# A change to a kernel

A Trainium2 kernel in raw Bass. Each change is traced through the code before it is run; then its result is given, and at the end why.

## The inputs

From the reference program:

~~~python
D_MODEL = 1024
BATCH = 1
SEQ = 512
DEPTH = 2
N_MIXERS = 2
HEAD_DIM_A = 64
DIL_GROUPS = ((128, 1), (512, 4), (2048, 16))
HEADS_PER_GROUP_A = 6
N_HEADS_A = HEADS_PER_GROUP_A * len(DIL_GROUPS)
WIDTH_A = N_HEADS_A * HEAD_DIM_A
N_BUCKETS = 32
T5_MAX_DISTANCE = 1024
N_HEADS_B = 16
QK_NOPE_DIM = 64
QK_ROPE_DIM = 32
V_HEAD_DIM = 64
Q_LORA_RANK = 256
KV_LORA_RANK = 128
WIDTH_B = N_HEADS_B * V_HEAD_DIM
IN_B = Q_LORA_RANK + KV_LORA_RANK + QK_ROPE_DIM + WIDTH_B
ROPE_THETA = 10000.0
Q_BLOCK = 128
DEPTH_A = (DEPTH + N_MIXERS - 1) // N_MIXERS
DEPTH_B = DEPTH // N_MIXERS
DEEPNORM_ALPHA = (2.0 * DEPTH) ** 0.25
DEEPNORM_BETA = (8.0 * DEPTH) ** -0.25
LN_EPS = 1e-5
RMS_EPS = 1e-6
NEG_INF = -1e30
N_META = 16
D_RNN = D_MODEL
LRU_HEADS = 16
LRU_HEAD_DIM = D_RNN // LRU_HEADS
CONV_A = 4
LRU_C = 8.0
D_CONV = D_MODEL
CONV_B = 3
N_GROUPS = 4
EXPERTS_PER_GROUP = 8
N_EXPERTS = N_GROUPS * EXPERTS_PER_GROUP
TOP_K = 2
D_EXPERT = D_MODEL // 2
BLK = 128
def setup_inputs(seed=0):
    out = dict(first_inputs(seed))
    for name, value in second_inputs(seed + 1).items():
        if name != "x":
            out[name + "_2"] = value
    return out
def setup_inputs(seed=0):
    import zlib
    import numpy as np
    out = dict(_drawn_inputs(seed))
    spreads = {}
    factors = {'c': 2.848,
     'rel_bias': 8.0,
     'ada_b': 8.0,
     'a_w_in': 4.845,
     'a_w_out': 6.33,
     'b_w_in': 2.958,
     'b_q_norm': 8.0,
     'b_w_uq': 8.0,
     'b_kv_norm': 8.0,
     'b_w_out': 2.967,
     'lru_conv_b_2': 3.353,
     'lru_b_a_2': 41.419,
     'lru_b_i_2': 21.352,
     'moe_b_group_2': 5.532,
     'moe_b_expert_2': 17.858}
    for name, (base, spread) in spreads.items():
        noise = np.random.default_rng([zlib.crc32(name.encode()), seed]).standard_normal(out[name].shape)
        drawn = base * np.exp(spread * noise) if base else spread * noise
        out[name] = __import__('jax').numpy.asarray(drawn.astype(out[name].dtype))
    for name, factor in factors.items():
        out[name] = (out[name] * factor).astype(out[name].dtype)
    return out
~~~

## The kernel

This version passes the check below. Parts that the changes do not touch are left out, as marked.

~~~python
from contextlib import ExitStack
import numpy as np
import concourse.bass as bass
from concourse import mybir
F32 = mybir.dt.float32
BF16 = mybir.dt.bfloat16
I32 = mybir.dt.int32
U32 = mybir.dt.uint32
ALU = mybir.AluOpType
ACT = mybir.ActivationFunctionType
AX = mybir.AxisListType
P = 128
D = 1024
DC = D // P
S = 512
NT = S // P
META = 16
TM = META + S
GROUPS = 3
HPG = 6
# ... lines 21 to 27 left out
NEG = -1e30
# ... lines 29 to 32 left out
SCALE_B = float(QW) ** -0.5
NE = 32
NG = 4
EPG = NE // NG
FE = 512
FC = FE // P
CAP = 64
HEAVY = 7
FIXED = 2
NBS = NE + HEAVY
# ... lines 43 to 49 stand in the diff
RING = 6
SLABS = 8
SLAB = 4096
# ... lines 53 to 58 left out
def constants():
    d = 255 - np.arange(2 * 256)
    sel = np.zeros((NB + 1, GROUPS, 512), np.float32)
    for g, dil in enumerate(DILS):
        step = dil // 4 if g == 2 else 1
# ... lines 64 to 104 left out
TURN = {k: n for n, k in enumerate(STREAM)}
def place_slabs():
    slot, use, prev, last, ring_at = [], [], [], {}, 0
    for n, (kind, l, _) in enumerate(STREAM):
# ... lines 109 to 143 left out
def routers_after(order, hold):
    after = [[order[i - 1]] if i else [] for i in range(len(order))]
    if hold:
        after[1:4] = [], [order[0]], [order[1], order[2]]
    return after
def with_router(out, l, order, hold=False):
# ... lines 150 to 156 stand in the diff
    for u in range(36):
        j += FILL_A.get(u, [])
    j += ["negmax2", "den2", "sgA_7", "sgA_8"]
# ... lines 160 to 171 left out
    j += with_router("outC", 0, (4, 0, 1, 2, 3), hold=True)
# ... lines 173 to 177 left out
for _i in range(10):
    FILL_A.setdefault(2 + 2 * _i, []).append(f"qkv1_{_i}")
    FILL_A.setdefault(26 + _i * 4 // 10, []).append(f"qkv2_{_i}")
# ... lines 181 to 199 left out
def build(nc, a, out):
    with ExitStack() as ctx:
        def sb(name, shape, dt=F32):
            return ctx.enter_context(nc.sbuf_tensor(name, shape, dt))
        def sem(name):
            return ctx.enter_context(nc.semaphore(name))
        ring = sb("ring", [P, RING * SLAB])
        arena = sb("arena", [P, 24576])
        lnp = sb("lnp", [P, 2, D])
        gate_b = sb("gate_b", [P, D])
        ident = sb("ident", [P, P])
        ones = sb("ones", [P, P])
        before = sb("before", [P, P], BF16)
        ones_h = sb("ones_h", [P, P], BF16)
# ... lines 214 to 220 left out
        expert_of = arena[:, 24528:24560]
        group_of = sb("group_of", [P, NE])
        negm = sb("negm", [P, GROUPS, NT, HPG])
# ... lines 224 to 226 left out
        slot_tok = arena[:, 23760:23760 + NBLK].bitcast(I32)
        half_id = arena[:, 23824:23824 + NBLK].bitcast(I32)
        pair_tok = arena[:, 23880:23880 + NPR].bitcast(I32)
# ... lines 230 to 235 stand in the diff
        ps = ctx.enter_context(nc.psum_tensor("ps", [P, 8, 512], F32))
        def at(o, n):
            return arena[:, o:o + n]
        X = at(0, 5 * D).rearrange("p (t d) -> p t d", d=D)
        HT = at(5120, DC * TM).rearrange("p (c t) -> p c t", t=TM)
        R0 = 9344
# ... lines 242 to 266 left out
        oT_b = HT[:, :, META:TM]
# ... lines 268 to 285 left out
        yo = [at(R0 + 7168 + 512 * i, 512) for i in range(2)]
        yin = [at(R0 + 2 * D * i, 2 * D).rearrange("p (k d) -> p k d", k=2) for i in range(5)]
        rw = at(R0 + 12288, 2 * DC * 36).rearrange("p (l c n) -> p l c n", l=2, c=DC)
        rb = at(R0 + 12864, 72).rearrange("p (l n) -> p l n", l=2)
# ... lines 290 to 297 stand in the diff
        g8 = at(RT + 880, 40).rearrange("p (t n) -> p t n", n=8)
        e8 = at(RT + 920, 40).rearrange("p (t n) -> p t n", n=8)
        gi8 = at(RT + 960, 40).bitcast(U32).rearrange("p (t n) -> p t n", n=8)
# ... lines 301 to 316 stand in the diff
        block_no = at(R0 + 15104, NBLK)
        assign_no = at(R0 + 15160, 10)
        part_no = at(R0 + 15170, 1)
        ovf = at(RT + 1250, NOVER + 1)
# ... lines 321 to 326 left out
        meta_x = X[:, 4, :]
# ... lines 328 to 340 left out
        consts_in, numbers_set, hot_ready = sem("consts_in"), sem("numbers_set"), sem("hot_ready")
# ... lines 342 to 353 left out
        factors_ready, yT_ready, silu_ready = sem("factors_ready"), sem("yT_ready"), sem("silu_ready")
# ... lines 355 to 361 left out
        route_ready = sem("route_ready")
        fac_in, fac_exp = sem("fac_in"), sem("fac_exp")
        s_ready, root_ready = sem("s_ready"), sem("root_ready")
# ... lines 365 to 371 stand in the diff
            sem(n) for n in ("gu_ready", "tanh_ready", "hs_ready", "tg_ready", "hb_ready", "y_ready", "yo_ready"))
        zg_ready, gate_done = sem("zg_ready"), sem("gate_done")
        yo_sent = [sem(f"yo_sent{i}") for i in range(2)]
# ... lines 375 to 385 left out
        def tokens(tile):
            return slice(0, META) if tile == 4 else slice(META + P * tile, META + P * (tile + 1))
        def rows_of(tile):
            return META if tile == 4 else P
        LN_TILES = [(l, t) for l, ts in ((0, range(4)), (1, range(4)), (2, (4, 0, 1, 2, 3)), (3, (4, 0, 1, 2, 3)),
                                         (4, range(4)), (5, range(4))) for t in ts]
        LN = {k: i for i, k in enumerate(LN_TILES)}
# ... lines 393 to 398 left out
        def taken(eng, name):
            eng.wait_ge(proj_free[JOB[name] % 2], JOB[name] // 2 + 1)
# ... lines 401 to 419 left out
        def done(eng, name):
            eng.wait_ge(proj_done, JOB[name] + 1)
# ... lines 422 to 425 left out
        def spread(ap, at_dim, n):
            dims = [list(x) for x in ap.ap]
            return bass.AP(ap.tensor, ap.offset, dims[:at_dim] + [[0, n]] + dims[at_dim:])
# ... lines 429 to 499 left out
        def _(sp):
# ... lines 501 to 505 left out
            def experts(l):
                chosen, first = {}, TURN[("expert", l, (0, 0))]
                for _, _, (at_, w) in expert_stream(l):
                    turn = TURN[("expert", l, (at_, w))]
                    if (at_, w) == (FIXED, 0):
                        sp.wait_ge(order_ready, l + 1)
# ... lines 512 to 525 left out
                o, base = ov[l], first + RING - 1
# ... lines 527 to 529 left out
                with sp.If(n_over > 0):
                    for j in range(NOVER):
                        with sp.If(n_over > j):
# ... lines 533 to 535 left out
                            for w in range(3):
                                sp.dma_start(expert_slab(base + w, w), expert_source(l, e, w)).then_inc(o["w"], 16)
# ... lines 538 to 556 left out
        def _(pe):
            count = [0]
            def begin(name, ahead=0):
                n = count[0] + ahead
                assert JOBS[n] == name, (JOBS[n], name)
                if n >= 2:
                    pe.wait_ge(proj_free[n % 2], n // 2)
                return ps[:, 2 * (n % 2), :], ps[:, 2 * (n % 2) + 1, :]
            def end(ins):
                ins.then_inc(proj_done, 1)
                count[0] += 1
            def product(dst, pairs):
                for i, (w, m) in enumerate(pairs):
                    ins = pe.matmul(dst, w, m, start=i == 0, stop=i == len(pairs) - 1)
                return ins
# ... lines 572 to 586 left out
            def out_and_turn(k, order, out_tile, router=None, early=(), hold=False):
                after = routers_after(order, hold)
# ... lines 589 to 600 left out
            def router(l):
                def tile(t):
                    n = TURNED[((3, 5)[l], t)]
                    for h in range(2):
                        pe.wait_ge(turn_copied[h], n + 1)
                    pe.wait_ge(rw_in, 16 * 8)
                    b0, _ = begin(f"router{l}_{t}")
                    end(product(b0[0:rows_of(t), 0:36], [(HT[:, k, tokens(t)], rw[:, l, k, :]) for k in range(DC)]))
# ... lines 609 to 641 left out
            def token_major(name, tile, y, parts, middle=None):
                n = len(parts)
                ks = range(n - 1 if name in started else 0, n)
                b0, b1 = started.pop(name) if name in started else begin(name)
                out_products(b0, 0, tile, y, parts, ks).then_inc(half_out, 1)
# ... lines 647 to 651 left out
            def modulation(l, s):
                acc = slab(TURN[("ada", l, s)])[:, 0:512]
                pe.wait_ge(mod_sum, 6 * l + s + 1)
                b0, _ = begin(f"mod{l}_{s}")
# ... lines 656 to 658 left out
            def gate_rows(l):
                pe.wait_ge(diag_ready, l + 1)
                b0, b1 = begin(f"gateb{l}")
# ... lines 662 to 665 left out
            b0, _ = begin("params")
            end(pe.transpose(b0[:, 0:NROWS], prow[0:NROWS, :], ident[0:NROWS, 0:NROWS]))
            b0, _ = begin("taps")
# ... lines 669 to 671 left out
            for g in range(3):
                b0, _ = begin(f"toep{g}")
                end(product(b0[0:HPG, :], [(relb[0:NB + 1, HPG * g:HPG * (g + 1)], bsel[0:NB + 1, g, :])]))
            def mod_product(i, ahead):
# ... lines 676 to 680 left out
                b0, b1 = begin(name, ahead)
# ... lines 682 to 704 left out
            def qkv(g, i):
# ... lines 706 to 714 left out
                else:
                    n = i - 6
                    b0, _ = begin(f"qkv{g}_{i}")
# ... lines 718 to 724 left out
            def rows_job(name):
                g = int(name[-1])
                pe.wait_ge(probs_ready, (24, 30, 36)[g])
                b0, _ = begin(name)
# ... lines 729 to 803 left out
            for c in range(9):
                b0, _ = begin(f"fac_{c}")
# ... lines 806 to 822 left out
            b0, _ = begin("rms0")
            end(product(b0, [(ones[:], sgB[:, 0, :]), (ones[:], sgB[:, 1, :])]))
            b0, _ = begin("rms1")
# ... lines 826 to 840 left out
            for t in range(NT):
                b0, b1 = begin(f"vB_{t}")
# ... lines 843 to 845 left out
            def qn_kn(h):
                b0, _ = begin(f"qn_{h}")
                end(product(b0[0:QW, :], [(wq[:, k, QW * h:QW * (h + 1)], latB[:, k, :]) for k in range(2)]))
                b0, _ = begin(f"kn_{h}")
# ... lines 850 to 908 left out
            def lru_gates(c):
                pe.wait_ge(bd_in[c % 2], 16 * 4 * (c // 2 + 1))
                pe.wait_ge(xc_ready, c + 1)
                for i, name in enumerate(("ra", "ri")):
                    b0, b1 = begin(f"{name}_{c}")
                    for h, b in enumerate((b0, b1)):
                        ins = pe.matmul(b[:, 0:264], wa_bd[:, c % 2, i, :], xcs[c % 2][:, 264 * h:264 * h + 264], start=True, stop=True)
                    end(ins)
# ... lines 917 to 932 left out
            out_and_turn(3, (4, 0, 1, 2, 3), lambda t, middle: token_major(f"outC_{t}", t, lambda k: yT[:, k, tokens(t)], parts_c, middle),
                         router(0), hold=True)
            def route(l):
                tiles = range(5 if l == 0 else 4)
                pe.wait_ge(onehot_ready, l + 1)
                b0, _ = begin(f"ranks{l}")
# ... lines 939 to 950 stand in the diff
                    o = P * (c % 4)
                    ins = pe.transpose(ps[:, c // 4, o:o + n], rows[0:n, c:D:DC], ident[0:n, 0:n])
                return ins
            def wide(w, j, rows_t, bank_):
                for k in range(DC):
                    for i in range(2):
                        ins = pe.matmul(ps[CAP * i:CAP * (i + 1), bank_, 256 * j:256 * (j + 1)], rows_t[:, k, :],
                                        w[:, k, 256 * i:256 * (i + 1)], start=k == 0, stop=k == DC - 1)
                return ins
            def turn_hidden(src, bank_):
                for c in range(2):
                    ins = pe.transpose(ps[:, bank_, P * c:P * (c + 1)], src[:, c:256:2], ident[:])
                return ins
            def down(w, hidden, bank_):
                for k in range(FC):
                    for i in range(2):
                        o = D * (k % 2) + 512 * i
                        ins = pe.matmul(ps[CAP * i:CAP * (i + 1), bank_, :], hidden[:, k // 2, k % 2, :], w[:, k // 2, o:o + 512],
# ... lines 969 to 1004 left out
            def over_blocks(l):
                o, base = ov[l], TURN[("expert", l, (0, 0))] + RING - 1
                pe.wait_ge(route_ready, l + 1)
                n_over = pe.value_load(over_i[0:1, NOVER:NOVER + 1], min_val=0, max_val=NOVER)
                with pe.If(n_over > 0):
                    for j in range(NOVER):
                        with pe.If(n_over > j):
                            pe.wait_ge(o["x"], 16 * (j + 1))
                            turn_rows(xe[0], CAP).then_inc(o["xt"], 1)
# ... lines 1014 to 1016 left out
                            wide(expert_slab(base + 1, 1), 1, xeT[0][:, :, 0:CAP], 2).then_inc(o["g"], 1)
# ... lines 1018 to 1020 left out
                            down(expert_slab(base + 2, 2), hb[0], 6).then_inc(o["y"], 1)
# ... lines 1022 to 1085 left out
        def job_bank(name, n=512):
            return ps[:, bank(name), 0:n]
# ... lines 1088 to 1096 left out
        def _(act):
            own = [0]
            def mark(ins):
                own[0] += 1
                ins.then_inc(act_own, 1)
            def settle():
                act.wait_ge(act_own, own[0])
            def free(ins, name):
                ins.then_inc(proj_free[JOB[name] % 2], 1)
# ... lines 1106 to 1203 left out
            def silu_tanh(name, dst, n=512):
                done(act, name)
                act.activation(dst, job_bank(name, n), ACT.Tanh, scale=0.5).then_inc(silu_ready, 1)
# ... lines 1207 to 1241 left out
            act.activation(at(R0 + 9216, 3 * S)[0:HPG, :], at(R0 + 9216, 3 * S)[0:HPG, :], ACT.Exp).then_inc(fac_exp, 1)
# ... lines 1243 to 1245 left out
            for c in range(3):
                done(act, f"lat_{c}")
                act.activation(sgB[:, c, :], job_bank(f"lat_{c}"), ACT.Square).then_inc(lat_sq, 1)
# ... lines 1249 to 1333 left out
            def experts(l):
# ... lines 1335 to 1348 left out
                with act.If(n_over > 0):
                    for j in range(NOVER):
                        with act.If(n_over > j):
                            act.wait_ge(o["xt"], j + 1)
                            for c in range(DC):
                                act.activation(xeT[0][:, c, 0:CAP], turned_pair(CAP)[:, c, :], ACT.Identity,
# ... lines 1355 to 1363 left out
                        with act.Else():
                            act.nop()
                with act.Else():
# ... lines 1367 to 1374 stand in the diff
            for c in range(DC):
                done(act, f"cg_{c}")
                if c >= 2:
                    taken(act, f"cv_{c - 2}")
                free(act.activation(halves(cgs[c % 2]), job_pair(f"cg_{c}", 257), ACT.Copy), f"cg_{c}")
# ... lines 1380 to 1387 left out
        def _(vec):
            own = [0]
            def mark(ins):
                own[0] += 1
                ins.then_inc(vec_own, 1)
            def settle():
                vec.wait_ge(vec_own, own[0])
            def step(ins):
                mark(ins)
                settle()
            def free(ins, name):
                ins.then_inc(proj_free[JOB[name] % 2], 1)
# ... lines 1400 to 1427 left out
            def modulation(l, s):
                name = f"mod{l}_{s}"
                done(vec, name)
                o = PROWS["ada_b"] + 24 * l + 4 * s
                free(vec.scalar_tensor_tensor(mod[:, l, 4 * s:4 * s + 4], job_bank(name, 4), 1.0 if s in (2, 3) else 0.0,
                                              cols[:, o:o + 4], ALU.add, ALU.add), name)
            def turn_copy(k, t):
                n = TURNED[(k, t)]
                r = rows_of(t)
# ... lines 1437 to 1440 left out
                for c in range(4):
                    scale, bias = turn_scales(k, t, 4 + c)
                    ins = vec.tensor_scalar(HT[:, 4 + c, tokens(t)], src[:, r * c:r * (c + 1)], scale, bias, ALU.mult, ALU.add)
# ... lines 1444 to 1451 stand in the diff
                        turn_copy(k, order[i - (2 if hold and i == 2 else 1)])
                    finish(t, 1)
# ... lines 1454 to 1468 stand in the diff
                    done(vec, name)
                    mark(vec.tensor_tensor(lg[0:r, t, 0:NG], job_bank(name)[0:r, 0:NG], rb[0:r, l, 0:NG], ALU.add))
                    free(vec.tensor_tensor(lg[0:r, t, 8:40], job_bank(name)[0:r, NG:36], rb[0:r, l, NG:36], ALU.add), name)
                return tile
            def clear_routing():
                vec.wait_ge(rw_in, 16 * 8)
                mark(vec.memset(lg, 0.0))
                mark(vec.memset(ohb, 0.0))
                mark(vec.memset(cnt[:, 3, :], 0.0))
                settle()
                step(vec.memset(lg[:, :, NG:8], NEG))
            def gate_diagonals(l):
                for c in range(DC):
                    ins = vec.tensor_scalar(gate_b[:, P * c:P * (c + 1)], ident[:], mod[:, l, 16 + c:17 + c], None, ALU.mult)
# ... lines 1483 to 1485 left out
            def gate_copy(l):
                done(vec, f"gateb{l}")
                free(vec.tensor_copy(halves(gate_b[:]), job_pair(f"gateb{l}")), f"gateb{l}")
            for g in range(3):
                done(vec, f"toep{g}")
                free(vec.tensor_copy(brow[0:HPG, g, :], job_bank(f"toep{g}")[0:HPG, :]), f"toep{g}")
            def mod_copy(i):
                vec.wait_ge(mod_row, i + 1)
                vec.tensor_copy(mod_rows[i], job_bank(f"mod0_{FIRST_MODS[i]}")).then_inc(mod_sum, 1)
# ... lines 1495 to 1521 left out
            def scores_max_a(u):
# ... lines 1523 to 1529 left out
                if g == 0:
# ... lines 1531 to 1536 left out
                    vec.tensor_reduce(negm[:, 0, n, h:h + 1], sp[:, 0:w], AX.X, ALU.max, negate=True).then_inc(max_ready, 1)
                else:
# ... lines 1539 to 1541 left out
                    vec.tensor_reduce(negm[:, g, :, h], tiles4(sp), AX.X, ALU.max, negate=True).then_inc(max_ready, 1)
# ... lines 1543 to 1601 left out
            vec.tensor_tensor(m_, spread(t_, 1, 3), m_, ALU.subtract).then_inc(fac_in, 1)
# ... lines 1603 to 1608 left out
            vec.tensor_tensor(m_, m_, spread(s_, 1, 3), ALU.mult).then_inc(factors_ready, 1)
# ... lines 1610 to 1658 left out
            def residual(l, t, name, h):
                r, s = rows_of(t), slice(512 * h, 512 * h + 512)
                if (l - 1, t) in LN:
                    vec.wait_ge(ln_done, LN_DONE[(l - 1, t)])
                ins = vec.scalar_tensor_tensor(X[0:r, t, s], X[0:r, t, s], ALPHA, half_of(name, h)[0:r], ALU.mult, ALU.add)
                if h:
                    free(ins, name)
                    taken(vec, name)
                else:
                    step(ins)
                half_statistics(l, t, h)
# ... lines 1670 to 1751 left out
            for c in range(DC):
                name = f"uy_{c}"
                done(vec, name)
# ... lines 1755 to 1758 left out
                free(vec.scalar_tensor_tensor(halves(yT[:, c, :]), halves(tB), 1.0, job_pair(name, 264), ALU.add, ALU.mult), name)
# ... lines 1760 to 1767 left out
                vec.wait_ge(xc_ready, c + 1)
                if c:
# ... lines 1770 to 1881 stand in the diff
                mark(vec.tensor_copy(ovf[0:1, NOVER:NOVER + 1], cnt[0:1, 2, NE - 1:NE]))
                step(vec.tensor_reduce(ovf[0:1, 0:NOVER], ovt, AX.X, ALU.add))
                step(vec.tensor_scalar(ovf[0:1, 0:NOVER], ovf[0:1, 0:NOVER], float(NE - 1), None, ALU.min))
# ... lines 1885 to 1938 left out
            def combine(l, t, between=None):
# ... lines 1940 to 1948 left out
                vec.scalar_tensor_tensor(x, y[:, 1, :], gates[0:r, 1, t:t + 1], x, ALU.mult, ALU.add).then_inc(comb_done, 1)
# ... lines 1950 to 1959 left out
            def finished(t):
                x, mean, inv, _ = inverse_deviation(5, t)
                vec.wait_ge(lnp_in, 32 * 6)
                for h in range(2):
                    s = slice(512 * h, 512 * h + 512)
                    mark(vec.scalar_tensor_tensor(x[:, s], x[:, s], mean, lnp[:, 0, s], ALU.subtract, ALU.mult))
                    settle()
# ... lines 1967 to 1969 left out
            order = (4, 0, 1, 2, 3)
            for i, t in enumerate(order):
                combine(0, t, (lambda: scaled(order[i - 1])) if i else None)
            scaled(3)
            turn_copy(4, 3)
            for c in range(DC):
                z = zpad[c % 2]
                taken(vec, f"cg_{c}")
                done(vec, f"cv_{c}")
                free(vec.tensor_tensor(halves(z), halves(cgs[c % 2]), job_pair(f"cv_{c}", 257), ALU.mult), f"cv_{c}")
# ... lines 1980 to 1983 left out
                for k in (1, 2):
                    step(vec.scalar_tensor_tensor(y, z[:, k:S + k], tap(k), y, ALU.mult, ALU.add))
# ... lines 1986 to 1992 stand in the diff
                combine(1, t)
                if t:
# ... lines 1995 to 1999 left out
        def _(pool):
            own = [0]
            def mark(ins):
                own[0] += 1
                ins.then_inc(pool_own, 1)
            def settle():
                pool.wait_ge(pool_own, own[0])
            mark(pool.memset(ident[:], 0.0))
            mark(pool.memset(before[:], 1.0))
            mark(pool.memset(ones[:], 1.0))
            settle()
            pool.affine_select(out=ident[:], in_=ident[:], compare_op=ALU.not_equal, fill=1.0, base=0,
                               pattern=[[-1, P]], channel_multiplier=1).then_inc(pool_set, 1)
            pool.memset(ones_h[:], 1.0).then_inc(pool_set, 1)
            pool.affine_select(out=before[:], in_=before[:], compare_op=ALU.is_gt, fill=0.0, base=0,
                               pattern=[[1, P]], channel_multiplier=-1).then_inc(pool_set, 1)
            pool.wait_ge(pool_set, 3)
            pool.memset(relb[NB:NB + 1, :], NEG).then_inc(prow_set, 1)
# ... lines 2018 to 2056 left out
            pool.dma_start(X[:, 0:NT, :], a["x"][0].rearrange("(t p) d -> p t d", p=P)).then_inc(x_back, 16)
            pool.wait_ge(factors_ready, 1)
            pool.wait_ge(lnp_in, 32)
            for t in range(NT):
                affine(0, t)
                pool.dma_start(x1_d[P * t:P * (t + 1), :], X[:, t, :]).then_inc(x1_out, 16)
# ... lines 2063 to 2074 left out
            pool.dma_start(X[:, 0:NT, :], x1_d.rearrange("(t p) d -> p t d", p=P)).then_inc(x1_back, 16)
            pool.dma_start(meta_x[0:META, :], a["meta_tokens_2"]).then_inc(meta_in, 16)
            def load_bd(c):
                if c >= 2:
                    done(pool, f"ri_{c - 2}")
                for i, w in enumerate((a["lru_w_a_2"], a["lru_w_i_2"])):
# ... lines 2081 to 2084 left out
            settle()
# ... lines 2086 to 2094 left out
            pool.iota(column_no, pattern=[[0, 2], [1, CAP]], base=0, channel_multiplier=0, allow_small_or_imprecise_dtypes=True)\
                .then_inc(numbers_set, 1)
            fives = block_no[:, FIXED:FIXED + 5 * HEAVY].rearrange("p (g j) -> p g j", j=5)
            lights = NE - FIXED - HEAVY
            for at_, pattern, first in ((block_no[:, 0:FIXED], [[1, FIXED]], NBS - FIXED),
                                        (fives[:, :, 0:2], [[2, HEAVY], [1, 2]], 0),
                                        (fives[:, :, 2:5], [[3, HEAVY], [1, 3]], 2 * HEAVY),
                                        (block_no[:, FIXED + 5 * HEAVY:NBS], [[1, lights - 3 * HEAVY]], 5 * HEAVY),
# ... lines 2103 to 2110 stand in the diff
                for i, v in enumerate((a["ln_g_2"][l, 0], a["ln_b_2"][l, 0])):
                    pool.dma_start(row_cols[:, l, i, :], v.rearrange("(p c) -> p c", c=DC)).then_inc(row_cols_in, 16)
                pool.dma_start(rw[:, l, :, 0:NG], a["moe_w_group_2"][l].rearrange("(c p) n -> p c n", p=P)).then_inc(rw_in, 16)
                pool.dma_start(rw[:, l, :, NG:36], a["moe_w_expert_2"][l].rearrange("(c p) n -> p c n", p=P)).then_inc(rw_in, 16)
                vg, ve = a["moe_b_group_2"][l], a["moe_b_expert_2"][l]
                pool.dma_start(rb[:, l, 0:NG], bass.AP(vg.tensor, vg.offset, [[0, P], [1, NG]])).then_inc(rw_in, 16)
                pool.dma_start(rb[:, l, NG:36], bass.AP(ve.tensor, ve.offset, [[0, P], [1, NE]])).then_inc(rw_in, 16)
            def rows_out(l, t):
                r0 = P * t
                pool.wait_ge(normed, 2 * LN[(2 + 2 * l, t)] + 2)
                pool.dma_start(h_d[l][r0:r0 + rows_of(t), :], X[0:rows_of(t), t, :]).then_inc(h_out, 16)
# ... lines 2122 to 2138 left out
            def experts(l):
# ... lines 2140 to 2158 left out
                with pool.If(n_over > 0):
                    for j in range(NOVER):
                        with pool.If(n_over > j):
                            gather_rows(l, slot_tok[0:CAP, NBS + j:NBS + j + 1], xe[0][0:CAP]).then_inc(o["x"], 16)
# ... lines 2163 to 2215 left out
~~~

## The check

Each version is built for the chip and then run in the instruction-level simulator with its race detector on. The run must end, and the outputs must be finite and agree with the reference within bounds. A version can fail by a data race, a semaphore race, a deadlock, NaN or inf, wrong values, a read of memory that it has not written, or a refusal by the build. The simulator fills memory that was never written with NaN and refuses most reads of bytes that still belong to an earlier tile. The race detector takes semaphore waits and drains, with what follows from them, as order. Queue order serves between TensorE's matmuls and transposes, except in the row-tile case below; on another engine it does not order a compute instruction's write after an earlier compute instruction's read, whatever the distance. It also counts as data races, when nothing orders them, two engines on one PSUM bank and 32-partition quadrant, reads included; two matmuls from different row tiles of one tiling mode into one bank and quadrant; and two Pool instructions in which different Q7 cores both read or both write the same 16 partitions, the cores being counted from each operand's start partition. A wait on an engine's compute instruction covers its earlier compute instructions. Most reads of SBUF or PSUM bytes last written under another tensor's name are refused, padding included.

## Change 1, to the kernel above

~~~diff
--- before.py
+++ after.py
@@ -43,7 +43,7 @@
 NPR = (NBS + 1) // 2
 NOVER = 16
 NBLK = NBS + NOVER
-EMPTY = 1 << 20
+EMPTY = 1 << 12
 ALPHA = 4.0 ** 0.25
 LN_EPS = 1e-5
 RMS_EPS = 1e-6
@@ -150,7 +150,7 @@
     j = []
     for t, done_ in zip(order, routers_after(order, hold)):
         j += [f"{out}_{t}"] + [f"router{l}_{s}" for s in done_]
-    return j + [f"router{l}_{order[-1]}", f"ranks{l}", f"table{l}"]
+    return j + [f"router{l}_{order[-1]}", f"ranks{l}", f"order{l}", f"table{l}"]
 def plan_jobs():
     j = ["params", "taps"] + [f"toep{g}" for g in range(3)] + [f"mod0_{s}" for s in FIRST_MODS]
     j += [f"qkv0_{i}" for i in range(10)]
@@ -230,6 +230,7 @@
         row_cols = arena[:, 23900:23900 + 4 * DC].rearrange("p (l i c) -> p l i c", l=2, i=2)
         key_bias = sb("key_bias", [P, NE])
         upper = sb("upper", [P, 1])
+        empty_row = negm[0:1].rearrange("p g t h -> p (g t h)")[:, 0:NBLK]
         order_i = mod[0:NE].rearrange("p l n -> p (l n)")[:, 0:1].bitcast(I32)
         over_i = sb("over_i", [1, NOVER + 1], I32)
         gates = arena[:, 24560:24570].rearrange("p (k t) -> p k t", k=2)
@@ -290,8 +291,7 @@
         lg = at(R0 + 12936, 5 * 40).rearrange("p (t n) -> p t n", n=40)
         RT = R0 + 13136
         elm = at(RT, 5 * NE).rearrange("p (t n) -> p t n", n=NE)
-        oh1 = at(RT + 160, 5 * NE).rearrange("p (t n) -> p t n", n=NE)
-        oh2 = at(RT + 320, 5 * NE).rearrange("p (t n) -> p t n", n=NE)
+        oh = at(RT + 160, 10 * NE).rearrange("p (k t n) -> p k t n", k=2, n=NE)
         adr = at(RT + 480, 5 * NE).rearrange("p (t n) -> p t n", n=NE)
         tq = at(RT + 640, 5 * NE).rearrange("p (t n) -> p t n", n=NE)
         ohb = at(RT + 800, 80).bitcast(BF16).rearrange("p (t n) -> p t n", n=NE)
@@ -301,16 +301,18 @@
         ei8 = at(RT + 1000, 40).bitcast(U32).rearrange("p (t n) -> p t n", n=8)
         sm = at(RT + 1040, 80).rearrange("p (n t) -> p n t", t=5)
         cnt = at(RT + 1120, 4 * NE).rearrange("p (n e) -> p n e", e=NE)
-        key, rank, heavy, base_of, need, over_at = (at(23936 + NE * i, NE) for i in range(6))
+        key, key_col, heavy, base_of, need, over_at = (at(23936 + NE * i, NE) for i in range(6))
         need_i = at(23936 + NE * 6, NE).bitcast(I32)
-        rank_i = at(24160, 5 * NE).bitcast(I32).rearrange("p (t n) -> p t n", n=NE)
-        row_of = at(R0, 10).rearrange("p (t k) -> p t k", k=2)
-        block_of = at(R0 + 16, 10).rearrange("p (t k) -> p t k", k=2)
+        full = at(24160, NE)
+        above = at(24160 + NE, NE // 2).bitcast(BF16)
+        slot_i = at(24160 + 2 * NE, 10).bitcast(I32)
+        place_i = at(24160 + 3 * NE, 20).bitcast(I32)
+        rank = at(24160 + 4 * NE, NE)
+        slot_of = at(R0 + 20, 10).rearrange("p (t k) -> p t k", k=2)
+        place = at(R0, 10 * 2)
         picked = at(R0 + 32, 2 * 5 * NE).rearrange("p (k t n) -> p k t n", k=2, n=NE)
-        blk = at(R0 + 352, 5 * NE).rearrange("p (t n) -> p t n", n=NE)
         emptied = at(R0 + 7168, NBLK)
         row_hot = at(R0 + 576, 10 * P).rearrange("p (i r) -> p i r", r=P)
-        compared = at(R0 + 576, NE * NE).rearrange("p (a b) -> p a b", b=NE)
         block_hot = at(R0 + 1856, 10 * NBLK).rearrange("p (i b) -> p i b", b=NBLK)
         ovt = at(R0 + 6656, NOVER * NE)[0:1].rearrange("p (j e) -> p j e", e=NE)
         column_no = at(R0 + 14976, P)
@@ -365,7 +367,7 @@
         lam_a, lam_b = sem("lam_a"), sem("lam_b")
         rw_in, h_out = sem("rw_in"), sem("h_out")
         pg_in, pg_exp, onehot_ready, tok_ready = (sem(n) for n in ("pg_in", "pg_exp", "onehot_ready", "tok_ready"))
-        order_ready = sem("order_ready")
+        order_ready, above_ready = sem("order_ready"), sem("above_ready")
         xe_landed = [sem(f"xe_landed{i}") for i in range(3)]
         xt_done, xet_copied, xet_half = sem("xt_done"), sem("xet_copied"), sem("xet_half")
         gu_ready, tanh_ready, hs_ready, tg_ready, hb_ready, y_ready, yo_ready = (
@@ -939,12 +941,17 @@
                 for t in tiles:
                     product(b0[:, NE * t:NE * (t + 1)], [(before[:], ohb[:, t, :])] + [(ones_h[:], ohb[:, s, :]) for s in range(t)])
                 end(product(b0[:, 160:192], [(ones_h[:], ohb[:, s, :]) for s in tiles]))
+                pe.wait_ge(above_ready, l + 1)
+                b0, _ = begin(f"order{l}")
+                end(product(b0[:, 0:NE], [(ones_h[0:NE, :], above[0:NE, :])]))
                 b0, _ = begin(f"table{l}")
                 n = 2 * len(tiles)
+                pe.wait_ge(numbers_set, 9)
+                pe.matmul(b0[:, 0:NBLK], ones[0:1, :], empty_row, start=True, stop=False)
                 for i in range(n):
                     r = rows_of(i // 2)
                     pe.wait_ge(hot_ready, (0, 10)[l] + i + 1)
-                    ins = pe.matmul(b0[:, 0:NBLK], row_hot[0:r, i, :], block_hot[0:r, i, :], start=i == 0, stop=i == n - 1)
+                    ins = pe.matmul(b0[:, 0:NBLK], row_hot[0:r, i, :], block_hot[0:r, i, :], start=False, stop=i == n - 1)
                 end(ins)
             def turn_rows(rows, n):
                 for c in range(DC):
@@ -1367,8 +1374,9 @@
                     act.nop()
             def route(l):
                 act.wait_ge(pg_in, l + 1)
-                mark(act.activation(adr[:, :, 0:NG], adr[:, :, 0:NG], ACT.Exp))
-                act.activation(sm[:, 5, :], sm[:, 4, :], ACT.Exp).then_inc(pg_exp, 1)
+                nt = 5 if l == 0 else 4
+                mark(act.activation(adr[:, 0:nt, 0:NG], adr[:, 0:nt, 0:NG], ACT.Exp))
+                act.activation(sm[:, 5, 0:nt], sm[:, 4, 0:nt], ACT.Exp).then_inc(pg_exp, 1)
             route(0)
             experts(0)
             combined_and_turned(4, 3, (4, 0, 1, 2, 3))
@@ -1444,8 +1452,8 @@
                     if c < 3:
                         mark(ins)
                 ins.then_inc(turn_copied[1], 1)
-            def finish_and_turn(k, order, finish, logits=None, hold=False):
-                after = routers_after(order, hold)
+            def finish_and_turn(k, order, finish, logits=None, choose=None, hold=False):
+                after, pending = routers_after(order, hold), []
                 for i, t in enumerate(order):
                     finish(t, 0)
                     if i > hold:
@@ -1454,15 +1462,44 @@
                     variance(k - 1, t)
                     late = list(after[i]) if logits else []
                     if late and i < len(order) - 1:
+                        pending.append(late[0])
                         logits(late.pop(0))
                     normalise(k - 1, t)
                     for s in late:
                         logits(s)
+                        pending.append(s)
                     if hold and i == 2:
                         turn_copy(k, order[1])
+                    while pending and i < len(order) - 1:
+                        choose(pending.pop(0))
                 turn_copy(k, order[-1])
                 if logits:
+                    for s in pending:
+                        choose(s)
                     logits(order[-1])
+                    choose(order[-1])
+            def choose(l, order):
+                def tile(t):
+                    r = rows_of(t)
+                    taken(vec, f"router{l}_{t}")
+                    settle()
+                    step(vec.max(g8[:, t, :], lg[:, t, 0:8]))
+                    step(vec.max_index(gi8[:, t, :], g8[:, t, :], lg[:, t, 0:8]))
+                    step(vec.tensor_copy(sm[:, 1, t:t + 1], gi8[:, t, 0:1]))
+                    step(vec.tensor_scalar(tq[:, t, :], group_of[:], sm[:, 1, t:t + 1], 1.0, ALU.is_equal, ALU.subtract))
+                    step(vec.scalar_tensor_tensor(elm[:, t, :], tq[:, t, :], -NEG, lg[:, t, 8:40], ALU.mult, ALU.add))
+                    step(vec.max(e8[:, t, :], elm[:, t, :]))
+                    step(vec.max_index(ei8[:, t, :], e8[:, t, :], elm[:, t, :]))
+                    step(vec.tensor_copy(sm[:, 2:4, t], ei8[:, t, 0:2]))
+                    for k in range(2):
+                        mark(vec.tensor_scalar(oh[:, k, t, :], expert_of[:], sm[:, 2 + k, t:t + 1], None, ALU.is_equal))
+                    settle()
+                    ins = vec.tensor_tensor(ohb[0:r, t, :], oh[0:r, 0, t, :], oh[0:r, 1, t, :], ALU.add)
+                    if t == order[-1]:
+                        ins.then_inc(onehot_ready, 1)
+                    else:
+                        mark(ins)
+                return tile
             def logits(l):
                 def tile(t):
                     r, name = rows_of(t), f"router{l}_{t}"
@@ -1770,112 +1807,77 @@
                     lru_scan(c - 1)
             lru_scan(7)
             clear_routing()
-            finish_and_turn(3, (4, 0, 1, 2, 3), lambda t, h: residual(2, t, f"outC_{t}", h), logits(0), hold=True)
+            finish_and_turn(3, (4, 0, 1, 2, 3), lambda t, h: residual(2, t, f"outC_{t}", h), logits(0), choose(0, (4, 0, 1, 2, 3)), hold=True)
             def route(l):
-                tiles = range(5 if l == 0 else 4)
-                taken(vec, f"router{l}_2")
-                taken(vec, f"router{l}_3")
+                nt = 5 if l == 0 else 4
+                mark(vec.tensor_tensor(adr[:, 0:nt, 0:NG], lg[:, 0:nt, 0:NG], spread(g8[:, 0:nt, 0], 2, NG), ALU.subtract))
                 settle()
-                for t in range(5):
-                    mark(vec.max(g8[:, t, :], lg[:, t, 0:8]))
-                settle()
-                for t in range(5):
-                    mark(vec.max_index(gi8[:, t, :], g8[:, t, :], lg[:, t, 0:8]))
-                mark(vec.tensor_tensor(adr[:, :, 0:NG], lg[:, :, 0:NG], spread(g8[:, :, 0], 2, NG), ALU.subtract))
-                settle()
-                step(vec.tensor_copy(sm[:, 1, :], gi8[:, :, 0]))
-                for t in range(5):
-                    mark(vec.tensor_scalar(tq[:, t, :], group_of[:], sm[:, 1, t:t + 1], None, ALU.is_equal))
-                settle()
-                step(vec.tensor_tensor(elm, lg[:, :, 8:40], tq, ALU.mult))
-                step(vec.tensor_scalar(tq, tq, 1.0, -NEG, ALU.subtract, ALU.mult))
-                step(vec.tensor_tensor(elm, elm, tq, ALU.add))
-                for t in range(5):
-                    mark(vec.max(e8[:, t, :], elm[:, t, :]))
-                settle()
-                for t in range(5):
-                    mark(vec.max_index(ei8[:, t, :], e8[:, t, :], elm[:, t, :]))
-                vec.tensor_tensor(sm[:, 4, :], e8[:, :, 1], e8[:, :, 0], ALU.subtract).then_inc(pg_in, 1)
-                settle()
-                for k in range(2):
-                    mark(vec.tensor_copy(sm[:, 2 + k, :], ei8[:, :, k]))
-                settle()
-                for t in range(5):
-                    mark(vec.tensor_scalar(oh1[:, t, :], expert_of[:], sm[:, 2, t:t + 1], None, ALU.is_equal))
-                    mark(vec.tensor_scalar(oh2[:, t, :], expert_of[:], sm[:, 3, t:t + 1], None, ALU.is_equal))
-                settle()
-                if l == 0:
-                    mark(vec.tensor_tensor(ohb[0:META, 4, :], oh1[0:META, 4, :], oh2[0:META, 4, :], ALU.add))
-                vec.tensor_tensor(ohb[:, 0:4, :], oh1[:, 0:4, :], oh2[:, 0:4, :], ALU.add).then_inc(onehot_ready, 1)
-                vec.wait_ge(pg_exp, l + 1)
-                step(vec.tensor_reduce(sm[:, 6, :], adr[:, :, 0:NG], AX.X, ALU.add))
-                step(vec.scalar_tensor_tensor(sm[:, 7, :], sm[:, 5, :], 1.0, sm[:, 6, :], ALU.add, ALU.mult))
-                step(vec.reciprocal(gates[:, 0, :], sm[:, 7, :]))
-                mark(vec.tensor_tensor(gates[:, 1, :], gates[:, 0, :], sm[:, 5, :], ALU.mult))
+                vec.tensor_tensor(sm[:, 4, 0:nt], e8[:, 0:nt, 1], e8[:, 0:nt, 0], ALU.subtract).then_inc(pg_in, 1)
                 name = f"ranks{l}"
                 done(vec, name)
                 b = job_bank(name)
-                nt = 5 if l == 0 else 4
                 c = b[:, 0:NE * nt].rearrange("p (t n) -> p t n", n=NE)
-                A, T_ = adr[:, 0:nt, :], tq[:, 0:nt, :]
-                B = blk[:, 0:nt, :]
-                ci = rank_i[:, 0:nt, :]
                 load = b[:, 160:192]
+                A, T_ = elm[:, 0:nt, :], tq[:, 0:nt, :]
                 mark(vec.scalar_tensor_tensor(key, load, 64.0, key_bias[:], ALU.mult, ALU.add))
                 mark(vec.tensor_scalar(need_i, load, float(CAP - 1), None, ALU.add))
-                mark(vec.tensor_copy(ci, c))
                 settle()
-                mark(vec.tensor_tensor(compared, spread(key, 1, NE), spread(key, 2, NE), ALU.is_gt))
+                mark(vec.tensor_tensor(key_col[0:NE], key[0:NE], ident[0:NE, 0:NE], ALU.mult))
                 mark(vec.tensor_scalar(need_i, need_i, 6, None, ALU.arith_shift_right))
-                mark(vec.tensor_scalar(ci, ci, 6, None, ALU.arith_shift_right))
                 settle()
-                mark(vec.tensor_reduce(rank, compared, AX.X, ALU.add))
-                mark(vec.tensor_copy(T_, ci))
+                mark(vec.tensor_reduce(cnt[0:NE, 1, 0:1], key_col[0:NE], AX.X, ALU.add))
                 mark(vec.tensor_copy(need, need_i))
                 settle()
-                vec.wait_ge(numbers_set, 8)
-                mark(vec.scalar_tensor_tensor(key[0:NE], rank[0:NE], part_no[0:NE], expert_of[0:NE], ALU.is_equal, ALU.mult))
+                vec.tensor_scalar(above[0:NE], key[0:NE], cnt[0:NE, 1, 0:1], None, ALU.is_lt).then_inc(above_ready, 1)
+                done(vec, f"order{l}")
+                free(vec.tensor_copy(rank, job_bank(f"order{l}", NE)), f"order{l}")
+                taken(vec, f"order{l}")
+                vec.wait_ge(numbers_set, 9)
                 mark(vec.tensor_scalar(heavy, rank, float(HEAVY), None, ALU.is_lt))
                 mark(vec.scalar_tensor_tensor(base_of, rank, float(HEAVY), rank, ALU.min, ALU.add))
-                free(vec.scalar_tensor_tensor(A, T_, float(-CAP), c, ALU.mult, ALU.add), name)
-                taken(vec, name)
+                mark(vec.scalar_tensor_tensor(key[0:NE], rank[0:NE], part_no[0:NE], expert_of[0:NE], ALU.is_equal, ALU.mult))
                 settle()
+                mark(vec.tensor_tensor(need, need, heavy, ALU.subtract))
+                mark(vec.tensor_scalar(full, heavy, float(CAP), float(CAP), ALU.mult, ALU.add))
                 mark(vec.tensor_reduce(cnt[0:NE, 0, 0:1], key[0:NE], AX.X, ALU.add))
-                mark(vec.tensor_tensor(need, need, heavy, ALU.subtract))
                 mark(vec.scalar_tensor_tensor(over_at, heavy, float(1 - NBS), base_of, ALU.add, ALU.add))
-                mark(vec.tensor_tensor(B, T_, spread(base_of, 1, nt), ALU.add))
-                mark(vec.scalar_tensor_tensor(T_, T_, 1.0, spread(heavy, 1, nt), ALU.subtract, ALU.is_ge))
+                mark(vec.scalar_tensor_tensor(A, spread(base_of, 1, nt), float(CAP), c, ALU.mult, ALU.add))
                 settle()
                 vec.tensor_copy(order_i, cnt[0:NE, 0, 0:1]).then_inc(order_ready, 1)
                 step(vec.tensor_scalar(need, need, 1.0, 0.0, ALU.subtract, ALU.max))
-                step(vec.tensor_tensor_scan(cnt[:, 2, :], need, cnt[:, 3, :], 0.0, ALU.add, ALU.add))
+                mark(vec.tensor_tensor_scan(cnt[:, 2, :], need, cnt[:, 3, :], 0.0, ALU.add, ALU.add))
+                free(vec.tensor_tensor(T_, c, spread(full, 1, nt), ALU.is_ge), name)
+                taken(vec, name)
+                settle()
                 step(vec.tensor_tensor(need, cnt[:, 2, :], need, ALU.subtract))
                 step(vec.tensor_tensor(over_at, need, over_at, ALU.subtract))
-                step(vec.tensor_tensor(T_, T_, spread(over_at, 1, nt), ALU.mult))
-                step(vec.tensor_tensor(B, B, T_, ALU.add))
-                for k, oh in enumerate((oh1, oh2)):
-                    mark(vec.tensor_tensor(picked[:, k, 0:nt, :], oh[:, 0:nt, :], A, ALU.mult))
-                    mark(vec.tensor_tensor(oh[:, 0:nt, :], oh[:, 0:nt, :], B, ALU.mult))
+                step(vec.scalar_tensor_tensor(T_, T_, float(CAP), spread(over_at, 1, nt), ALU.mult, ALU.mult))
+                step(vec.tensor_tensor(A, A, T_, ALU.add))
+                step(vec.tensor_tensor(picked[:, :, 0:nt, :], oh[:, :, 0:nt, :], spread(A, 1, 2), ALU.mult))
+                step(vec.tensor_reduce(slot_of[:, 0:nt, :].rearrange("p t k -> p k t"), picked[:, :, 0:nt, :], AX.X, ALU.add))
+                slots = slot_of.rearrange("p t k -> p (t k)")
+                step(vec.tensor_copy(slot_i[:, 0:2 * nt], slots[:, 0:2 * nt]))
+                mark(vec.tensor_scalar(place_i[:, 0:2 * nt], slot_i[:, 0:2 * nt], CAP - 1, None, ALU.bitwise_and))
+                mark(vec.tensor_scalar(place_i[:, 10:10 + 2 * nt], slot_i[:, 0:2 * nt], 6, None, ALU.arith_shift_right))
                 settle()
-                for k, oh in enumerate((oh1, oh2)):
-                    mark(vec.tensor_reduce(row_of[:, 0:nt, k], picked[:, k, 0:nt, :], AX.X, ALU.add))
-                    mark(vec.tensor_reduce(block_of[:, 0:nt, k], oh[:, 0:nt, :], AX.X, ALU.add))
-                settle()
+                step(vec.tensor_copy(place, place_i))
                 for i in range(2 * nt):
-                    t, k = i // 2, i % 2
-                    mark(vec.tensor_scalar(row_hot[:, i, :], column_no, row_of[:, t, k:k + 1], None, ALU.is_equal))
-                    vec.tensor_scalar(block_hot[:, i, :], block_no, block_of[:, t, k:k + 1], assign_no[:, i:i + 1],
+                    mark(vec.tensor_scalar(row_hot[:, i, :], column_no, place[:, i:i + 1], None, ALU.is_equal))
+                    vec.tensor_scalar(block_hot[:, i, :], block_no, place[:, 10 + i:11 + i], assign_no[:, i:i + 1],
                                       ALU.is_equal, ALU.mult).then_inc(hot_ready, 1)
+                vec.wait_ge(pg_exp, l + 1)
+                step(vec.tensor_reduce(sm[:, 6, 0:nt], adr[:, 0:nt, 0:NG], AX.X, ALU.add))
+                step(vec.scalar_tensor_tensor(sm[:, 7, 0:nt], sm[:, 5, 0:nt], 1.0, sm[:, 6, 0:nt], ALU.add, ALU.mult))
+                step(vec.reciprocal(gates[:, 0, 0:nt], sm[:, 7, 0:nt]))
+                mark(vec.tensor_tensor(gates[:, 1, 0:nt], gates[:, 0, 0:nt], sm[:, 5, 0:nt], ALU.mult))
                 name = f"table{l}"
                 done(vec, name)
-                step(vec.tensor_scalar(emptied, job_bank(name, NBLK), 0.0, float(EMPTY), ALU.is_equal, ALU.mult))
-                free(vec.scalar_tensor_tensor(emptied, job_bank(name, NBLK), -1.0, emptied, ALU.add, ALU.add), name)
-                taken(vec, name)
-                mark(vec.tensor_copy(slot_tok, emptied))
-                settle()
+                step(vec.tensor_copy(slot_tok, job_bank(name, NBLK)))
                 lo, hi = slice(0, CAP), slice(CAP, P)
                 vec.tensor_scalar(pair_tok[lo], slot_tok[lo, 0:NBS:2], 1, None, ALU.arith_shift_right).then_inc(tok_ready, 1)
                 vec.tensor_scalar(pair_tok[hi, 0:NBS // 2], slot_tok[hi, 1:NBS:2], 1, None, ALU.arith_shift_right).then_inc(tok_ready, 1)
+                free(vec.tensor_copy(emptied, job_bank(name, NBLK)), name)
+                taken(vec, name)
                 vec.tensor_scalar(half_id, emptied, 2.0, upper[:, 0:1], ALU.mult, ALU.add).then_inc(tok_ready, 1)
                 vec.tensor_scalar(slot_tok[lo, NBS:NBLK], slot_tok[lo, NBS:NBLK], 1, None, ALU.arith_shift_right).then_inc(tok_ready, 1)
                 step(vec.tensor_tensor(ovt, spread(cnt[0:1, 2, :], 1, NOVER), spread(expert_of[0:1, 0:NOVER], 2, NE), ALU.is_le))
@@ -1986,7 +1988,7 @@
                 done(vec, f"bg_{c}")
                 free(vec.tensor_tensor(y, y, job_bank(f"bg_{c}"), ALU.mult), f"bg_{c}")
             clear_routing()
-            finish_and_turn(5, range(NT), lambda t, h: residual(4, t, f"outD_{t}", h), logits(1))
+            finish_and_turn(5, range(NT), lambda t, h: residual(4, t, f"outD_{t}", h), logits(1), choose(1, range(NT)))
             route(1)
             experts(1)
             for t in range(NT):
@@ -2103,8 +2105,9 @@
                                         (block_no[:, NBS:NBLK], [[1, NOVER]], NBS)):
                 pool.iota(at_, pattern=pattern, base=first, channel_multiplier=0, allow_small_or_imprecise_dtypes=True)\
                     .then_inc(numbers_set, 1)
-            pool.iota(assign_no, pattern=[[2 * P, 5], [1, 2]], base=1, channel_multiplier=2, allow_small_or_imprecise_dtypes=True)\
+            pool.iota(assign_no, pattern=[[2 * P, 5], [1, 2]], base=-EMPTY, channel_multiplier=2, allow_small_or_imprecise_dtypes=True)\
                 .then_inc(numbers_set, 1)
+            pool.memset(empty_row, float(EMPTY)).then_inc(numbers_set, 1)
             pool.iota(part_no, pattern=[[0, 1]], base=0, channel_multiplier=1, allow_small_or_imprecise_dtypes=True)\
                 .then_inc(numbers_set, 1)
             for l in range(2):
~~~

### Trace

1. The hunks, in order.
- `EMPTY` becomes 4096.
- Job `order{l}` is added between ranks and table.
- `empty_row` is a view of `negm`, partition 0, 55 columns.
- `oh1`/`oh2` become one `oh`.
- The scratch at 24160 is recut into `full`, `above`, `slot_i`, `place_i`, `rank`. `slot_of` and `place` sit at R0.
- Semaphore `above_ready` is added.
- PE gains the order product and an `empty_row` matmul that opens the table group.
- ACT's exps are limited to `nt` tiles.
- `choose` runs per tile inside `finish_and_turn`.
- The vector `route` is rewritten.
- Pool: `assign_no` base is -4096, and a memset of `empty_row` is added.

2. Sizes. NBS = 32+7 = 39 and NBLK = 55. `negm` has 3·4·6 = 72 columns, so 55 fit. `full` is 24160–24191, `above` 24192–24207 (16 words, 32 bf16), `slot_i` 24224–24233, `place_i` 24256–24275, `rank` 24288–24319. Old `rank_i` covered 24160–24319, so the extent is the same. `place` is R0..R0+19, `slot_of` R0+20..29, `picked` from R0+32. None overlap.

3. `numbers_set`. The increments are `column_no` 1, five `block_no` iotas, `assign_no`, the memset and `part_no`: 9. Vector and PE both wait for 9, and no smaller value is relied on, so every one must have completed.

4. Does the Pool memset race with attention's use of `negm`? Pool has earlier passed `pool.wait_ge(factors_ready, 1)`, and its later x1 output depends on finished first-mixer tiles. Attention's maxima and their readers precede those. The lines between that hide any other use of `negm` are left out. The name is the same tensor, so the name rule does not apply.

5. Table values. `assign_no` = -4096 + 2p + 256t + k. An occupied slot gives 4096 - 4096 + id = id (at most 1055); an empty one gives 4096. Old code gave id+1-1, and 2^20 - 1 for empty. The shifted empty row is 2048, beyond the 528 tokens. `half_id` for empty is at least 8192, beyond 2112 half rows. The gather's bound lines are left out. All integers are exact in fp32.

6. The table group. `pe.matmul(..., ones[0:1, :], empty_row, start=True, stop=False)` writes all 128 partitions and 55 columns of one bank; the rest use `start=False`. The Trainium skill's PSUM page says the first matmul clears the bits and later ones add where set. Every column is set, so every later product adds. K=1 and K=16 both start at partition 0, so no second row tile appears.

7. `choose` order. For l=0 with hold, `after` = [[],[],[4],[0,1],[2]]. Trip i=2: logits(4), then choose(4). i=3: logits(0), logits(1), choose 0, 1. i=4: logits(2), and choose(2) is pending; after `turn_copy` come choose(2), logits(3), choose(3). Tile 3 is `order[-1]` and increments `onehot_ready` once. For l=1: choose 0, 1, then 2 and 3 at the end; one increment. Ranks waits `l + 1`, and waiting on the last covers earlier `ohb` writes. The router job order is unchanged.

8. Is each read in `choose` ordered? `taken(vec, router)` waits for the logits' second write, which covers the first. Every following write is a `step`, and the two `oh` writes settle. Unused rows of tile 4 hold zeros from `clear_routing`; the NEG columns are stepped there. The mask is 0 or -1, times 1e30, plus the logit: finite and equivalent to before. `ohb` uses only `[0:r]`.
These buffers are now written while the output projection still runs. `lg`, `ohb` and `cnt`, which bracket them, were already cleared before it. The views hidden in 242–285 cannot be checked.

9. Exp and gates. `adr` is no longer reused as A (now `elm`), so the late `vec.wait_ge(pg_exp, l + 1)` still finds the exps. `elm` was last read by a stepped `max_index`, and `tq` by a stepped op. For l=1 only four tiles are used, and `combine(1, t)` uses four.

10. Rank. `key_col` keeps the diagonal, and its reduce is partition p's key. `above[p,e]` = key[e] < key_p; summed over p by `ones_h[0:NE]` it counts experts with larger keys, as `compared` did. The later write of `key` follows `done(order)`, and PE waited `above_ready`, so the unmarked read is ordered.

11. Can the jobs deadlock? Let ranks be n. Order (n+1) waits for job n-1, the last router, freed in logits. Vector frees order, then ranks with `T_`. Table (n+2) waits for ranks' free. The vector's `hot_ready` writes precede `done(table)`. No cycle. Each job is freed once, and ranks and order use different banks.

12. Slots. Old row = c - 64·floor(c/64), block = base + floor(c/64) + overflow. New slot = 64·base + c + [c ≥ 64+64·heavy]·64·over_at. Since c is an integer, the test equals the old floor - 1 ≥ heavy. AND 63 and shift 6 recover row and block. For l=1, `place` copies four stale columns that nobody reads; layer 0 wrote all twenty. One PSUM operand per op, and the SBUF inputs start at partition 0.

13. The table tail. Old code finished all PSUM reads before `tok_ready`. Now `free(vec.tensor_copy(emptied, job_bank(name, NBLK)), name)` follows the two `pair_tok` increments. Could Pool gather, and PE's `turn_rows` write `ps[:, c // 4, ...]` in bank 0, while `emptied` reads the table there? The table bank is 0 or 2, and the added job changes parity. The answer depends on the `tok_ready` count Pool waits for and on PE's first waits in `experts`; both are left out. A wait for 3 or more, or one on the table's free, would order it. No printed line shows an unordered write.
The other tail reads close: `slot_tok` is stepped before `pair_tok`, and `taken` precedes `half_id`.

14. Weighing. Values, job order, counts and shapes agree throughout. The riskiest new access is the late `emptied` read from the table bank, a possible data race that the hidden waits decide; its own release is `taken(vec, name)`. Second is `empty_row` over `negm`, ordered to its readers by the wait for 9. No printed line yields a certain fault, so a pass is the more likely outcome, with B as the main alternative.

Verdict before the run: it passes the check (chance of passing: 64 in 100).

### Result

The version passed the check. It also gave the right result on a Trainium2 chip.

## Why change 1 passed

A near version failed with a data race:

~~~text
RaceCondition: Single-core race (core 0)
WRITE(arena) without proper synchronization with prior op WRITE(arena) which is Pool instruction #135, but this WRITE is only synchronized with Pool instructions through #108.
Prior Instruction I-18801 :  PL Iota wait:S[yT_ready]>=8 out=[dt.float32@arena_set+24320:[[24576, 128], [1, 128]]] pattern=[[0, 2], [1, 64]] base=0 channel_multiplier=0  update:S[numbers_set]++1
Current Instruction I-18808 :  PL Memset out=[dt.float32@arena_set+24320:[[24576, 1], [1, 55]]] mode=Const constant=1166016512  update:S[numbers_set]++1
~~~

From that version to this one:

~~~diff
--- before.py
+++ after.py
@@ -231,4 +231,5 @@
         key_bias = sb("key_bias", [P, NE])
         upper = sb("upper", [P, 1])
+        empty_row = negm[0:1].rearrange("p g t h -> p (g t h)")[:, 0:NBLK]
         order_i = mod[0:NE].rearrange("p l n -> p (l n)")[:, 0:1].bitcast(I32)
         over_i = sb("over_i", [1, NOVER + 1], I32)
@@ -290,5 +291,4 @@
         lg = at(R0 + 12936, 5 * 40).rearrange("p (t n) -> p t n", n=40)
         RT = R0 + 13136
-        empty_row = at(24320, NBLK)[0:1]
         elm = at(RT, 5 * NE).rearrange("p (t n) -> p t n", n=NE)
         oh = at(RT + 160, 10 * NE).rearrange("p (k t n) -> p k t n", k=2, n=NE)
~~~

The new operand `empty_row` needs 55 words on partition 0 that nobody else is using. It is easily placed wrongly, because the arena is full of hand-computed offsets. The near version put it at `at(24320, NBLK)[0:1]`. With `R0 = 9344`, `column_no = at(R0 + 14976, P)` also begins at 24320, so columns 24320 to 24374 of partition 0 belonged to both.

The message names that pair: the `column_no` Iota, pattern `[[0, 2], [1, 64]]`, and the Memset of constant 1166016512, which is 4096.0. Both are Pool writes, and the Memset was synchronized only through instruction #108 while the Iota is #135. A wait alone would not have repaired the values, since one buffer would have overwritten the other (not run).

The line `empty_row = negm[0:1].rearrange(...)[:, 0:NBLK]` moves the row to `negm`, which has 72 columns and is a separate tensor from the arena. Its old contents are the negated attention maxima. In the near run the Iota ahead of the Memset waits for `yT_ready` to reach 8, a product of a later mixer. On the reading side, PE waits `pe.wait_ge(numbers_set, 9)`, and all nine increments are needed to reach it.

The trace in hindsight. The forecast was right. Step 4 with step 3 decided it: `empty_row` is ordered after attention's use of `negm` and before PE's read. Step 4 never named the neighbour that broke the near version. Step 2 ended `rank` at 24319, one word short of `column_no`.

Step 13 is false in "the added job changes parity": that holds for `table0`, but two `order` jobs precede `table1`, so its parity is unchanged. Step 8 is loose in "Every following write is a `step`": the `ohb` sum is only marked or increments `onehot_ready`, which is the increment PE waits for. Step 14 calls `taken(vec, name)` the release of the bank, but the increment in `free` is the release and `taken` only waits for it.

Step 13's doubt about the late `emptied` read rested on left-out waits; no race was reported, and the chip result was right. Step 4 also leaned on left-out uses of `negm`, and step 5 on left-out gather bounds. The pass settles these for the checker.

To carry over. When a change adds a small constant row inside a hand-laid arena, convert every neighbouring `R0 + n` offset to an absolute range and check it against the new row, writes by the same Pool engine included.
